# A change to a kernel

A Trainium2 kernel in Tile. Each change is traced through the code before it is run; then its result is given, and at the end why.

## The inputs

From the reference program:

~~~python
D_MODEL = 1024
BATCH = 1
SEQ = 256
DEPTH = 4
GRID_W = 64
CTX_LEN = 256
N_MIXERS = 3
D_FF = 4 * D_MODEL
RMS_EPS = 1e-6
ROPE_BASE = 10000.0
Q_BLOCK = 128
FOURIER_GROUPS = 4
DIFF_HEADS = D_MODEL // 128
DIFF_HEAD_DIM = D_MODEL // (2 * DIFF_HEADS)
DIFF_V_DIM = 2 * DIFF_HEAD_DIM
MLA_HEADS = 16
MLA_NOPE_DIM = 64
MLA_ROPE_DIM = 32
MLA_V_DIM = 64
MLA_Q_RANK = 256
MLA_KV_RANK = 128
MLA_DOWN = MLA_Q_RANK + MLA_KV_RANK + MLA_ROPE_DIM
N_FOURIER = (DEPTH + 2) // 3
N_DIFF = (DEPTH + 1) // 3
N_MLA = DEPTH // 3
DEPTH_2 = 2
N_META = 16
BLOCK = 128
EPS = 1e-6
D_INNER = 2 * D_MODEL
SSD_HEAD_DIM = 64
SSD_HEADS = D_INNER // SSD_HEAD_DIM
SSD_GROUPS = 8
SSD_HEADS_PER_GROUP = SSD_HEADS // SSD_GROUPS
SSD_STATE = 128
CONV_WIDTH = 4
CONV_DIM = D_INNER + 2 * SSD_GROUPS * SSD_STATE
ATTN_HEAD_DIM = 64
ATTN_Q_HEADS = D_MODEL // ATTN_HEAD_DIM
ATTN_KV_HEADS = ATTN_Q_HEADS // 4
ATTN_REP = ATTN_Q_HEADS // ATTN_KV_HEADS
D_ATTN = ATTN_Q_HEADS * ATTN_HEAD_DIM
def setup_inputs(seed=0):
    out = dict(first_inputs(seed))
    for name, value in second_inputs(seed + 1).items():
        if name != "x":
            out[name + "_2"] = value
    return out
def setup_inputs(seed=0):
    import zlib
    import numpy as np
    out = dict(_drawn_inputs(seed))
    spreads = {}
    factors = {'fourier_b': 4.533,
     'diff_lambda_q1': 8.0,
     'diff_subln_g': 4.603,
     'mla_q_norm_g': 8.0,
     'mla_kv_norm_g': 8.0,
     'norm1_g_2': 2.787,
     'b_gate_2': 8.0,
     'conv_b_2': 6.111,
     'd_skip_2': 30.722,
     'ssd_norm_g_2': 4.14,
     'q_norm_g_2': 8.0,
     'k_norm_g_2': 8.0,
     'sinks_2': 8.0}
    for name, (base, spread) in spreads.items():
        noise = np.random.default_rng([zlib.crc32(name.encode()), seed]).standard_normal(out[name].shape)
        drawn = base * np.exp(spread * noise) if base else spread * noise
        out[name] = jnp.asarray(drawn.astype(out[name].dtype))
    for name, factor in factors.items():
        out[name] = (out[name] * factor).astype(out[name].dtype)
    return out
~~~

## The kernel

This version passes the check below. Parts that the changes do not touch are left out, as marked.

~~~python
import math
from contextlib import ExitStack
from types import SimpleNamespace
import numpy as np
import concourse.bass as bass
import concourse.tile as tile
from concourse import mybir
F32 = mybir.dt.float32
F32R = mybir.dt.float32r
AF = mybir.ActivationFunctionType
ALU = mybir.AluOpType
AX = mybir.AxisListType
P = 128
D = 1024
KT = D // P
DEPTH = 4
NL = 256
NF = 512
GRID_W = 64
EPS = 1e-6
DEPTH2 = 2
NMETA = 16
L2 = NMETA + NL
DFF = 4096
MIXG = 4
SWAP16 = [(i + 16) % 32 for i in range(32)]
SWAP8 = [i ^ 8 for i in range(32)]
def _units(w, kt, cols):
    k, m = w.shape
    nk, nm = k // (kt * P), m // cols
    return np.ascontiguousarray(
        w.reshape(nk, kt, P, nm, cols).transpose(3, 0, 2, 1, 4)
    ).reshape(nm, nk, P, kt * cols)
def _vecT(v):
    return np.ascontiguousarray(v.reshape(-1, P).T)
def _rot_perm():
    f = np.arange(16)
    return np.concatenate([f, 32 + f, 16 + f, 48 + f])
def _constants():
# ... lines 40 to 86 left out
    c["rope_d"] = np.concatenate([np.tile(co, (2, 1)), np.tile(si, (2, 1))], axis=1)
    co, si = axial(32)
    c["rope_m"] = np.concatenate([np.tile(co, (4, 1)), np.tile(si, (4, 1))], axis=1)
# ... lines 90 to 94 left out
    c["rot"] = np.concatenate(
        [np.tile(co[pm], (2, 1)), np.tile(si[pm], (2, 1))], axis=1).astype(f32)
    NEG = f32(-1e30)
# ... lines 98 to 100 left out
    t2 = np.arange(144, 272)[:, None]
# ... lines 102 to 106 left out
def prep(inp):
    f = {k: np.asarray(v) for k, v in inp.items()}
    o = dict(_constants())
    o["xtok"] = np.concatenate([f["x"][0], f["ctx"][0]], axis=0).reshape(4, P, 2, 512).transpose(0, 2, 1, 3)
    o["cT"] = np.ascontiguousarray(
        np.stack([f["c"][0], f["c_ctx"]], axis=1).reshape(KT, P, 2).transpose(1, 0, 2)).reshape(P, 16)
# ... lines 113 to 159 left out
    for l in range(DEPTH2):
# ... lines 161 to 176 left out
        dtb = np.tile(f["dt_bias_2"][l], 4).reshape(P, 1)
        al = np.tile(f["a_log_2"][l], 4).reshape(P, 1)
        dsk = _vecT(np.repeat(f["d_skip_2"][l], 64))
        sg = _vecT(f["ssd_norm_g_2"][l])
        qg = np.tile(f["q_norm_g_2"][l][pm], 2).reshape(P, 1)
        kg = np.tile(f["k_norm_g_2"][l][pm], 2).reshape(P, 1)
# ... lines 183 to 195 left out
    mm = np.zeros((P, 16), np.float32)
# ... lines 197 to 201 left out
PACKS = {
# ... lines 203 to 207 left out
BOTH = [(0, 0, NL), (1, NL, NF)]
V2 = dict(cw=0, cb=128, dtb=160, al=161, dsk=162, sg=178, qg=194, kg=195, bg=196, sk=212)
class Body:
    def __init__(self, ctx, tc, I, out, upto=None, dump=None):
        self.ctx, self.tc, self.nc, self.I, self.out = ctx, tc, tc.nc, I, out
        self.upto, self.dump = upto, dump
        self.n = 0
    def nm(self, s):
        self.n += 1
        return f"{s}_{self.n}"
    def pool(self, name, bufs=1, psum=False, ctx=None):
        kw = dict(space=bass.MemoryType.PSUM) if psum else {}
        return (ctx or self.ctx).enter_context(self.tc.tile_pool(name=name, bufs=bufs, **kw))
    def consts(self, name, pool, eng, late=False):
        parts = PACKS[name]
        t = pool.tile([P, sum(n for _, n in parts)], F32, name=name)
        d = eng.dma_start(t, self.I[name])
        if late:
            self.tc.keep_in_program_order(d)
        res, c = {}, 0
        for k, n in parts:
            res[k] = t[:, c:c + n]
            c += n
        return res
    def mm(self, cols=512):
        return self.ps.tile([P, 512], F32, tag="mm", name=self.nm("mm"))
    def aux(self):
        return self.pa.tile([P, 512], F32, tag="aux", name=self.nm("aux"))
    def sm(self, cols, tag=None):
        t = self.sp.tile([P, 16], F32, tag="sm", name=self.nm("sm"))
        return t[:, :cols]
    def g(self, dt=F32):
        return self.gp.tile([P, self.gcols], dt, tag="g", name=self.nm("g"))
    def raw(self, ap, cols):
        r = self.wr.tile([P, 2048], F32, tag="raw", name=self.nm("raw"))
        self.nc.sync.dma_start(r[:, :cols], ap)
        return r
    def loadw(self, ap, kt, c, by="c"):
# ... lines 246 to 249 left out
        for i in range(2):
# ... lines 251 to 254 left out
            hi = self.wh.tile([P, 1024], F32R, tag="whi", name=self.nm("whi"))
            lo = self.wl.tile([P, 1024], F32R, tag="wlo", name=self.nm("wlo"))
# ... lines 257 to 262 left out
            def get(part, k, c0, c1):
                i = c0 // (c // 2)
                return halves[i][part][:, k, c0 - i * c // 2:c1 - i * c // 2]
        else:
            def get(part, k, c0, c1):
                i = k // (kt // 2)
                return halves[i][part][:, k - i * kt // 2, c0:c1]
        return get
    def mm3(self, ps, w, c0, c1, xs, first=True, last=True):
        mm = self.nc.tensor.matmul
        n = len(xs)
        for k in range(n):
            mm(ps, w(0, k, c0, c1), xs[k][0], start=first and k == 0, stop=False)
            mm(ps, w(0, k, c0, c1), xs[k][1], start=False, stop=False)
        for k in range(n):
            mm(ps, w(1, k, c0, c1), xs[k][0], start=False, stop=last and k == n - 1)
    def linear(self, aps, xs, n, evac, m0=0):
        for u, ap in enumerate(aps):
            w = self.loadw(ap, 8, 256)
            for j in range(2):
                ps = self.mm()
                self.mm3(ps[:, :n], w, j * P, j * P + P, xs)
                evac(m0 + 2 * u + j, ps)
                yield
    def linear_k(self, aps, xs, n, evac, m0=0):
        mm = self.nc.tensor.matmul
# ... lines 289 to 301 left out
        for i, ps in enumerate(pss):
            evac(m0 + i, ps)
        yield
    def pipe_begin(self, a, b, lag):
        self.pp = (a, b, lag, [])
    def pipe_feed(self, items, fill, rate):
        a, b, lag, q = self.pp
        due = 0.0
        for it in items:
            q.append((it, a(*it)))
            due += rate
            while due >= 1.0:
                next(fill, 0)
                due -= 1.0
            if len(q) > lag:
                it, r = q.pop(0)
                b(*it, r)
    def pipe_end(self, fill, rate):
        a, b, lag, q = self.pp
        while q:
            for _ in range(int(rate)):
                next(fill, 0)
            it, r = q.pop(0)
            b(*it, r)
    def pair(self, n):
        if 2 * n <= self.gcols:
            t = self.g(F32R)
            return t[:, :n], t[:, n:2 * n]
        return self.g(F32R)[:, :n], self.g(F32R)[:, :n]
    def split(self, src):
        nc = self.nc
        n = src.shape[-1]
        hi, lo = self.pair(n)
        nc.scalar.copy(hi, src)
        nc.vector.tensor_tensor(out=lo, in0=src, in1=hi.bitcast(F32), op=ALU.subtract)
        return hi, lo
    def rstd_of(self, ss, dst, scale):
# ... lines 339 to 341 left out
        v = self.tp.tile([P, 272], F32, tag="rv", name=self.nm("rv"), bufs=1)[:p, :n]
        t = self.tp.tile([P, 272], F32, tag="rt", name=self.nm("rt"), bufs=1)[:p, :n]
# ... lines 344 to 350 left out
    def norm_rstd(self, *sqs, scale=1.0 / D):
        nc = self.nc
        q = sqs[0].shape[-1] // 4
        ss = self.aux()
        for i, sq in enumerate(sqs):
            for g in range(4):
                nc.tensor.matmul(ss[32 * g:32 * g + 32, :q], self.ones[:, :32],
                                 sq[:, g * q:g * q + q], start=i == 0, stop=i == len(sqs) - 1)
        r = self.rp.tile([P, 272], F32, tag="r", name=self.nm("r"))
        self.rstd_of(ss[:, :q], r[:, :q], scale)
        return r
    def norm_bc(self, r, n):
        bc, q = self.aux(), n // 4
        for g in range(4):
            self.nc.tensor.matmul(bc[:, g * q:g * q + q], self.sel[:, g * P:g * P + P], r[:, :q],
                                  start=True, stop=True)
        return bc[:, :n]
    def rstd_bcast(self, sqs, n, scale):
        return self.norm_bc(self.norm_rstd(*sqs, scale=scale), n)
    def sumsq(self, xs, n):
        nc = self.nc
        acc = None
        for k, x in enumerate(xs):
            sq = self.tp.tile([P, 512], F32, tag="sq", name=self.nm("sq"), bufs=2)
# ... lines 375 to 377 left out
            else:
                a2 = self.tp.tile([P, 512], F32, tag="sqa", name=self.nm("sqa"), bufs=2)
# ... lines 380 to 382 left out
    def mod_land(self, uu, where):
# ... lines 384 to 388 left out
        if where in ("h", "l"):
            for i in range(2):
                pool, tag = (self.wh, "whi") if where == "h" else (self.wl, "wlo")
                t = pool.tile([P, 1024], F32R, tag=tag, name=self.nm(tag)).bitcast(F32)
                self.nc.sync.dma_start(t, ap[:, 1024 * i:1024 * i + 1024])
# ... lines 394 to 400 left out
    def mod_a(self, r):
        nc = self.nc
        ps = self.aux()
        for k in range(8):
            gq = k % 4
            nc.tensor.matmul(ps[32 * gq:32 * gq + 32, :256], self.silu_c[:, 32 * k:32 * k + 32],
                             r[k // 2][:, 256 * (k % 2):256 * (k % 2) + 256], start=k < 4, stop=k >= 4)
        sb = self.tp.tile([P, 512], F32, tag="sqa", name=self.nm("modsb"), bufs=2)
        nc.scalar.copy(sb[:, :256], ps[:, :256])
        return sb
# ... lines 411 to 416 left out
        t2 = self.sm(4)
# ... lines 418 to 424 left out
    def mod_units(self, units, dst, where="r"):
        prev = None
        for i, uu in enumerate(units):
            sb = self.mod_a(self.mod_land(uu, where[i % len(where)]))
            if prev:
                self.mod_b(*prev, dst)
            prev = (uu, sb)
            yield
        self.mod_b(*prev, dst)
# ... lines 434 to 449 left out
    def norm_scale(self, l, comp, gidx, mod):
        t = self.vp.tile([P, KT, 2], F32, tag="nsc", name=self.nm("nsc"), bufs=3)
        self.nc.vector.scalar_tensor_tensor(
            out=t, in0=mod[:, comp * 8:comp * 8 + 8, :], scalar=1.0,
            in1=self.gains[:, gidx * 8:gidx * 8 + 8].unsqueeze(2).to_broadcast([P, KT, 2]),
            op0=ALU.add, op1=ALU.mult)
        return t
    def modulate(self, streams, n, asc, mod, shc):
        nc = self.nc
        acc = self.sumsq([self.x[k][:, :n] for k in range(KT)], n)
        bc = self.rstd_bcast([acc], n, 1.0 / D)
        res = []
        for k in range(KT):
            hi, lo = self.pair(n)
            for s, c0, c1 in streams:
                self.mod_tile(k, s, c0, c1, bc[:, c0:c1], asc, mod[:, shc * 8 + k, s:s + 1], hi, lo)
            res.append((hi, lo))
        return res
    def resid(self, m, ps, streams, mod, gc):
        for s, c0, c1 in streams:
            self.nc.vector.scalar_tensor_tensor(
                out=self.x[m][:, c0:c1], in0=ps[:, c0:c1], scalar=mod[:, gc * 8 + m, s:s + 1],
                in1=self.x[m][:, c0:c1], op0=ALU.mult, op1=ALU.add)
    def norm_new(self, asc, mod, shc):
        nb = self.nb = SimpleNamespace(asc=asc, mod=mod, shc=shc, done=set(), bc={})
        nb.acc = self.tp.tile([P, 512], F32, tag="sqa", name=self.nm("sqa"), bufs=2)
        nb.hs = [self.pair(NF) for _ in range(KT)]
    def norm_add(self, m, c0, c1):
        nc, acc = self.nc, self.nb.acc
        if m == 0:
            nc.scalar.activation(acc[:, c0:c1], self.x[m][:, c0:c1], AF.Square)
            return
        sq = self.tp.tile([P, 512], F32, tag="sq", name=self.nm("sq"), bufs=2)
        nc.scalar.activation(sq[:, c0:c1], self.x[m][:, c0:c1], AF.Square)
        nc.vector.tensor_tensor(out=acc[:, c0:c1], in0=acc[:, c0:c1], in1=sq[:, c0:c1], op=ALU.add)
    def norm_mod(self, s, k):
        nb = self.nb
        if (s, k) in nb.done:
            return
        nb.done.add((s, k))
        _, c0, c1 = BOTH[s]
        self.mod_tile(k, s, c0, c1, nb.bc[s], nb.asc, nb.mod[:, nb.shc * 8 + k, s:s + 1], *nb.hs[k])
    def mod_tile(self, k, s, c0, c1, bc, asc, sh, hi, lo):
        nc = self.nc
        t = self.tp.tile([P, 512], F32, tag="t", name=self.nm("t"), bufs=2)
        nc.vector.scalar_tensor_tensor(
            out=t[:, c0:c1], in0=self.x[k][:, c0:c1], scalar=asc[:, k, s:s + 1],
            in1=bc, op0=ALU.mult, op1=ALU.mult)
        nc.scalar.activation(hi[:, c0:c1], t[:, c0:c1], AF.Identity, bias=sh)
        nc.vector.scalar_tensor_tensor(
            out=lo[:, c0:c1], in0=t[:, c0:c1], scalar=sh,
            in1=hi[:, c0:c1].bitcast(F32), op0=ALU.add, op1=ALU.subtract)
# ... lines 502 to 517 left out
        nb, mm = self.nb, self.nc.tensor.matmul
        ws = [self.loadw(ap, 8, 256) for ap in aps]
        pss = [self.mm() for _ in range(4)]
        def go(i, k, c0, c1):
            w, o = ws[i // 2], (i % 2) * P
            h, l = [t[:, c0:c1] for t in nb.hs[k]]
            mm(pss[i][:, c0:c1], w(0, k, o, o + P), h, start=k == 0, stop=False)
            mm(pss[i][:, c0:c1], w(0, k, o, o + P), l, start=False, stop=False)
            mm(pss[i][:, c0:c1], w(1, k, o, o + P), h, start=False, stop=k == 7)
# ... lines 527 to 546 left out
    def relu2(self, ps, n):
        nc = self.nc
        t = self.tp.tile([P, 512], F32, tag="t", name=self.nm("t"), bufs=2)
        nc.scalar.activation(t[:, :n], ps[:, :n], AF.Relu)
        s = self.tp.tile([P, 512], F32, tag="t2", name=self.nm("t2"), bufs=2)
        nc.scalar.activation(s[:, :n], t[:, :n], AF.Square)
        hi, lo = self.pair(n)
        nc.vector.tensor_copy(hi, s[:, :n])
        nc.vector.tensor_tensor(out=lo, in0=s[:, :n], in1=hi.bitcast(F32), op=ALU.subtract)
        return hi, lo
# ... lines 557 to 559 left out
            def ev(m, ps):
                hid[m] = self.relu2(ps, n)
# ... lines 562 to 577 left out
    def start(self, mod):
        nc, I = self.nc, self.I
        mm = nc.tensor.matmul
# ... lines 581 to 601 left out
        for s in range(2):
            ss = self.sm(4)
            for i in range(4):
                sq = self.tp.tile([P, 512], F32, tag="sq", name=self.nm("sq"), bufs=2)
# ... lines 606 to 655 left out
        sh16 = self.vp.tile([P, KT, 2], F32, tag="gb", name=self.nm("sh16"), bufs=2)
        nc.vector.tensor_scalar(out=sh16, in0=mod[:, 0:8, :], scalar1=16.0, scalar2=None, op0=ALU.mult)
        shh = self.vp.tile([P, KT, 2], F32R, tag="shh", name=self.nm("shh"), bufs=1)
        shl = self.vp.tile([P, KT, 2], F32R, tag="shl", name=self.nm("shl"), bufs=1)
# ... lines 660 to 674 left out
        for g in range(MIXG):
            for half in range(2):
# ... lines 677 to 686 left out
                q = self.tp.tile([P, 512], F32, tag="t2", name=self.nm("q"), bufs=2)
                nc.scalar.copy(q[:, :258], pq[1][:, :258])
                t = self.tp.tile([P, 512], F32, tag="t", name=self.nm("t"), bufs=2)
# ... lines 690 to 696 left out
        gb = self.vp.tile([P, KT, 2], F32, tag="gb", name=self.nm("gb"), bufs=2)
# ... lines 698 to 709 left out
        for m, ps in enumerate(pss):
# ... lines 711 to 714 left out
        def ev(m, ps, streams):
            evf(m, ps, streams)
            self.norm_add(m, *streams[0][1:])
# ... lines 718 to 724 left out
    def fourier_ev(self, mod, gb):
        nc = self.nc
        def ev(m, ps, streams):
            t = self.tp.tile([P, 512], F32, tag="t", name=self.nm("t"), bufs=2)
            for s, c0, cc in streams:
                nc.scalar.activation(t[:, c0:cc], ps[:, c0:cc], AF.Identity,
                                     bias=gb[:, m, s:s + 1], scale=mod[:, 16 + m, s:s + 1])
            c0, cc = streams[0][1], streams[-1][2]
            nc.vector.tensor_tensor(out=self.x[m][:, c0:cc], in0=self.x[m][:, c0:cc], in1=t[:, c0:cc], op=ALU.add)
        return ev
    def fourier(self, j, hs, streams, n, mod):
        nc = self.nc
        mm = nc.tensor.matmul
        gb = self.vp.tile([P, KT, 2], F32, tag="gb", name=self.nm("gb"), bufs=2)
# ... lines 739 to 796 left out
        def ev(m, ps):
            evf(m, ps, streams)
        yield from self.linear([self.I["fourier_w"][j, u] for u in range(4)], fs, n, ev)
    def rope_tile(self, ps, dst, cos, sin, r0, r1, n, mask):
        nc = self.nc
        sh = self.tp.tile([P, 512], F32, tag="t", name=self.nm("t"), bufs=2)
        t = self.tp.tile([P, 512], F32, tag="t2", name=self.nm("t2"), bufs=2)
        nc.vector.stream_shuffle(sh[r0:r1, :n], ps[r0:r1, :n], mask)
        nc.vector.tensor_tensor(out=t[r0:r1, :n], in0=ps[r0:r1, :n], in1=cos[r0:r1, :n], op=ALU.mult)
        nc.vector.tensor_tensor(out=sh[r0:r1, :n], in0=sh[r0:r1, :n], in1=sin[r0:r1, :n], op=ALU.mult)
        nc.vector.tensor_tensor(out=dst[r0:r1, :n], in0=t[r0:r1, :n], in1=sh[r0:r1, :n], op=ALU.add)
    def transpose_p(self, p, pts, qi):
        nc = self.nc
        ps = self.aux()
        for j in range(2 * len(pts)):
            nc.tensor.transpose(ps[:, j * P:j * P + P], p[:, j * P:j * P + P], self.ident)
        for i, pt in enumerate(pts):
            nc.scalar.copy(pt[:, :, qi * P:qi * P + P],
                           ps[:, 256 * i:256 * i + 256].rearrange("p (j q) -> p j q", q=P))
    def diff(self, mod, nxt):
        nc = self.nc
        I = self.I
# ... lines 819 to 822 left out
        pr = self.mixp.tile([P, 2, 64], F32, name="lampr")
        lv = lamv.rearrange("p (a b e) -> p a b e", a=2, b=2)
        nc.vector.tensor_tensor(out=pr, in0=lv[:, :, 0, :], in1=lv[:, :, 1, :], op=ALU.mult)
        l2 = self.mixp.tile([P, 2], F32, name="l2")
        nc.vector.tensor_reduce(out=l2, in_=pr, axis=AX.X, op=ALU.add)
        nc.scalar.activation(l2, l2, AF.Exp)
        nlam = self.mixp.tile([P, 1], F32, name="nlam")
        nc.vector.tensor_tensor(out=nlam, in0=l2[:, 1:2], in1=l2[:, 0:1], op=ALU.subtract)
        nc.vector.tensor_scalar(out=nlam, in0=nlam, scalar1=lam_init, scalar2=None, op0=ALU.subtract)
        sg = self.mixp.tile([P, 1], F32, name="sg")
# ... lines 833 to 835 left out
        def ev_rope(dst):
            def ev(m, ps):
                t = self.g()
                self.rope_tile(ps, t, cos, sin, 0, P, 256, SWAP16)
                nc.scalar.copy(t[:, 256:512], ps[:, 256:512])
                dst[m] = t
            return ev
        def kq(g):
            yield from self.linear([I["diff_w"][g]], hs, 512, ev_rope(ks), m0=2 * g)
            yield from self.linear([I["diff_w"][8 + g]], hs, 512, ev_rope(qs), m0=2 * g)
# ... lines 846 to 860 left out
        of, rr = {}, {}
# ... lines 862 to 904 left out
        def finish(g):
            ss = self.aux()
            for i in range(2):
                sq = self.tp.tile([P, 512], F32, tag="sq", name=self.nm("sq"), bufs=2)
# ... lines 909 to 912 left out
            r = self.rp.tile([P, 272], F32, tag="r", name=self.nm("r"))
            self.rstd_of(ss[:, :256], r[:, :256], 1.0 / P)
            for i in range(2):
# ... lines 916 to 919 left out
                t = self.tp.tile([P, 512], F32, tag="t", name=self.nm("t"), bufs=2)
# ... lines 921 to 923 left out
        def ev_kq0(m, ps):
            ev_rope(ks if m < 2 else qs)(m % 2, ps)
        def qkv(g):
            yield from kq(g)
            yield from val(g)
        def out(m, ps, streams=BOTH):
            if m == 0:
                nxt()
            self.resid(m, ps, streams, mod, 2)
            self.norm_add(m, streams[0][1], streams[-1][2])
# ... lines 934 to 956 left out
    def mla(self, streams, mod):
        nc = self.nc
        I = self.I
# ... lines 960 to 976 left out
        def nrm(ms, scale, n):
            bc = self.rstd_bcast([down[m][1][:, :n] for m in ms], n, scale)
            res = []
            for m in ms:
                t = self.tp.tile([P, 512], F32, tag="t", name=self.nm("t"), bufs=2)
                nc.vector.scalar_tensor_tensor(out=t[:, :n], in0=down[m][0][:, :n],
                                               scalar=self.mixv[:, 1 + m:2 + m], in1=bc[:, :n],
                                               op0=ALU.mult, op1=ALU.mult)
                res.append(self.split(t[:, :n]))
            return res
# ... lines 987 to 1014 left out
        def keys(hp):
            ps = self.mm()
            self.mm3(ps, wkv, hp * P, hp * P + P, kvn)
            for i in range(2):
                t = self.g()
                nc.scalar.copy(t[0:64, :512], ps[64 * i:64 * i + 64, :])
                nc.vector.tensor_copy(t[64:96, :512], down["kr"][64:96, :512])
                kn[2 * hp + i] = t
# ... lines 1023 to 1038 left out
            s = self.aux()
            nc.tensor.matmul(s, qn[h][:, qi * P:qi * P + P], kn[h][0:96, :512], start=True, stop=True)
            mx = self.sm(1)
            nc.vector.tensor_reduce(out=mx, in_=s, axis=AX.X, op=ALU.max)
            nm = self.sm(1)
            nc.vector.tensor_scalar(out=nm, in0=mx, scalar1=-scale, scalar2=None, op0=ALU.mult)
            p = self.g()
            ac = self.sm(1)
            nc.scalar.activation(p[:, :512], s, AF.Exp, bias=nm, scale=scale, accum_out=ac)
            r = self.sm(1)
            nc.vector.reciprocal(r, ac)
            nc.vector.tensor_scalar(out=p[:, :512], in0=p[:, :512], scalar1=r, scalar2=None, op0=ALU.mult)
            return p
        def values(h, qi, p):
            hp, i = h // 2, h % 2
            if qi == 0:
                pts[h] = [self.g()[:, :512].rearrange("p (j q) -> p j q", q=256) for _ in range(2)]
            self.transpose_p(p, pts[h], qi)
            if i == 1 and qi == 1:
                o = self.aux()
                for j in range(4):
                    for ii in range(2):
                        hf, e0 = (2 * hp + ii) // 8, ((2 * hp + ii) % 8) * 64
                        nc.tensor.matmul(o[64 * ii:64 * ii + 64, 0:256], vs[j, hf][:, e0:e0 + 64],
                                         pts[2 * hp + ii][j // 2][:, j % 2], start=j == 0, stop=j == 3)
                os_[hp] = self.split(o[:, :NL])
        def proj():
            for hp in range(1, 8):
                keys(hp)
                yield
                queries(hp)
                yield
        def out(m, ps):
            self.resid(m, ps, streams, mod, 2)
        keys(0)
        queries(0)
        pj = proj()
        wo = self.linear_k([I["mla_wo"][0], I["mla_wo"][1]], os_, NL, out)
        for hp in range(8):
            items = [(h, qi) for h in (2 * hp, 2 * hp + 1) for qi in range(2)]
            fill = pj if hp < 7 else wo
            if hp == 0:
                self.pipe_begin(scores, values, 2)
            self.pipe_feed(items, fill, 0.5 if hp < 7 else 1)
            yield
        self.pipe_end(wo, 1)
        self.drain(wo)
        yield from self.linear([I["mla_wo"][u] for u in (2, 3)], [os_[h] for h in range(8)], NL, out, m0=4)
    def run(self, gen, fill, rate, start=0, early=iter(())):
        due = 0.0
        for i, _ in enumerate(gen):
            if i >= 2:
                next(early, 0)
            if i < start:
                continue
            due += rate
            while due >= 1.0:
                next(fill, 0)
                due -= 1.0
    def chain(self, *gens):
        for g_ in gens:
            yield from g_
    def rows_silu(self):
        nc = self.nc
        nc.scalar.dma_start(self.silu_b, self.I["cB"][0:1].to_broadcast([P, 2 * D]))
        for i in range(4):
            v = self.silu_b[:, 512 * i:512 * i + 512]
            th = self.tp.tile([P, 512], F32, tag="t", name=self.nm("t"), bufs=2)
            nc.scalar.activation(th, v, AF.Tanh, scale=0.5)
            nc.vector.scalar_tensor_tensor(out=v, in0=th, scalar=1.0, in1=v, op0=ALU.add, op1=ALU.mult)
            nc.vector.tensor_scalar(out=v, in0=v, scalar1=0.5, scalar2=None, op0=ALU.mult)
    def drain(self, g):
        for _ in g:
            pass
    def dump_x(self, n):
        for k in range(KT):
            self.nc.sync.dma_start(self.dump[k][:, :n], self.x[k][:, :n])
    def setup(self):
        nc, I = self.nc, self.I
        self.cp = self.pool("cp")
        self.vp = self.pool("vp")
        self.sp = self.pool("sp", 16)
        self.wr = self.pool("wr", 3)
        self.wh = self.pool("wh", 5)
        self.wl = self.pool("wl", 5)
        self.tp = self.pool("tp", 2)
        self.rp = self.pool("rp", 3)
        self.ps = self.pool("ps", 4, psum=True)
        self.pa = self.pool("pa", 4, psum=True)
        k0 = self.consts("k0", self.cp, nc.sync)
        self.ident, self.gains, self.mixv = k0["ident"], k0["gains"], k0["mixv"]
        self.modb, self.cT, self.metaT = k0["mod_b"], k0["cT"], k0["metaT"]
        self.ones = self.cp.tile([P, 32], F32, name="ones")
        nc.vector.memset(self.ones, 1.0)
        self.eps = self.cp.tile([P, 1], F32, name="eps")
        nc.vector.memset(self.eps, EPS)
    def first(self):
        nc, I = self.nc, self.I
        with ExitStack() as ctx:
            self.x = [t[:, NMETA:] for t in self.xt]
            self.mixp = self.pool("mixp", ctx=ctx)
            self.gp = self.pool("gp", 38, ctx=ctx)
            self.gcols = 520
            mp = self.pool("modp", ctx=ctx)
            cT = self.cT
            self.silu_c = mp.tile([P, 256], F32, name="silu_c")
            nc.vector.memset(self.silu_c, 0.0)
            th = mp.tile([P, 16], F32, name="th_c")
            nc.scalar.activation(th, cT, AF.Tanh, scale=0.5)
            nc.vector.scalar_tensor_tensor(out=th, in0=th, scalar=1.0, in1=cT, op0=ALU.add, op1=ALU.mult)
            nc.vector.tensor_scalar(
                out=self.silu_c.rearrange("p (k c) -> p k c", c=32)[:, :, 0:2],
                in0=th.rearrange("p (k c) -> p k c", c=2), scalar1=0.5, scalar2=None, op0=ALU.mult)
            mods = [mp.tile([P, 48, 2], F32, name=f"mod{l}") for l in range(DEPTH)]
            for m_ in mods:
                nc.vector.memset(m_, 0.0)
            self.silu_b = mp.tile([P, 2 * D], F32, name="silu_b")
            self.junk = mp.tile([P, D], mybir.dt.bfloat16, name="junk")
            for l in range(DEPTH):
                n = NF if l < DEPTH - 1 else NL
                streams = BOTH if l < DEPTH - 1 else BOTH[:1]
                mod = mods[l]
                def nxt_mix(l=l):
                    self.norm_new(self.norm_scale(l + 1, 1, l + 1, mods[l + 1]), mods[l + 1], 0)
                if l == 0:
                    self.start(mod)
                    self.rows_silu()
                elif l == 1:
                    self.drain(self.diff(mod, lambda: self.norm_new(self.norm_scale(1, 4, 5, mods[1]), mods[1], 3)))
                elif l == 2:
                    self.drain(self.mla(BOTH[:1], mod))
                    n, streams = NL, BOTH[:1]
                else:
                    asc = self.norm_scale(l, 1, l, mod)
                    hs = self.modulate(streams, n, asc, mod, 0)
                    self.drain(self.fourier(l // 3, hs, streams, n, mod))
                if self.upto == (1, l, 0):
                    self.dump_x(n)
                    return False
                hs = None
                if l >= 2:
                    asc = self.norm_scale(l, 4, 4 + l, mod)
                    hs = self.modulate(streams, n, asc, mod, 3)
                if l == 0:
                    rows = self.mod_rows(1, (2,) * 6, mods[1])
                elif l == 1:
                    rows = self.chain(self.mod_rows(2, (2, 2, 1, 1, 1, 1), mods[2]),
                                      self.mod_rows(3, (1,) * 6, mods[3]))
                w2 = {(ch, i): I["mlp_w2"][l, ch, i] for ch in range(4) for i in range(4)}
                def ev(m, ps, st=None, mod=mod, streams=streams):
                    self.resid(m, ps, st or streams, mod, 5)
                    if st:
                        self.norm_add(m, st[0][1], st[-1][2])
                mlp = self.mlp_gen([I["mlp_w1"][l, u] for u in range(16)], w2, hs, n, ev, nxt_mix if l < 2 else None)
                self.run(mlp, rows, (0.5, 0.6, 0.3, 0)[l], 12,
                         self.mod_units([20, 21, 22, 23], mod) if l == 0 else iter(()))
                if l != 1:
                    self.drain(rows)
                if self.upto == (1, l, 1):
                    self.dump_x(n)
                    return False
            acc = self.sumsq([self.x[k][:, :NL] for k in range(KT)], NL)
            bc = self.rstd_bcast([acc], NL, 1.0 / D)
            for k in range(KT):
                nc.vector.scalar_tensor_tensor(out=self.x[k][:, :NL], in0=self.x[k][:, :NL],
                                               scalar=self.gains[:, 64 + k:65 + k], in1=bc[:, :NL],
                                               op0=ALU.mult, op1=ALU.mult)
        return True
    def norm2(self, gidx):
        nc = self.nc
        acc = self.sumsq(self.x, L2)
        bc = self.rstd_bcast([acc], L2, 1.0 / D)
        res = []
        for k in range(KT):
            t = self.tp.tile([P, 512], F32, tag="t", name=self.nm("t"), bufs=2)
            nc.vector.scalar_tensor_tensor(out=t[:, :L2], in0=self.x[k],
                                           scalar=self.gains[:, gidx * 8 + k:gidx * 8 + k + 1],
                                           in1=bc[:, :L2], op0=ALU.mult, op1=ALU.mult)
            res.append(self.split(t[:, :L2]))
        return res
    def dt_path(self, hs, l, v):
        nc, I = self.nc, self.I
        mm = nc.tensor.matmul
        S = {}
        n = L2
        w = self.loadw(I["w_dt"][l], 8, 128, by="k")
        ps = self.mm()
# ... lines 1226 to 1249 left out
        for j, (c0, cn) in enumerate(((0, 128), (128, 128), (256, 16))):
            nc.tensor.transpose(pt[0:cn, 64 * j:64 * j + 64], dd[0:64, c0:c0 + cn], self.ident[0:64, 0:64])
            a = self.sc.tile([P, 64], F32, tag=f"dT{j}", name=self.nm("dT"))
# ... lines 1253 to 1255 left out
        ps = self.aux()
# ... lines 1257 to 1261 left out
        cs = self.sc.tile([P, 96], F32, tag="cs", name=self.nm("cs"))
# ... lines 1263 to 1265 left out
        csc = self.sc.tile([16, 32], F32, tag="csc", name=self.nm("csc"))
        nc.vector.tensor_scalar(out=csc, in0=ps[0:16, 96:128], scalar1=-1.0, scalar2=None, op0=ALU.mult)
        self.dT, self.cs, self.csc = dT, cs, csc
    def conv(self, m, ps):
        nc = self.nc
        t = self.tp.tile([P, 512], F32, tag="t", name=self.nm("t"), bufs=2)
# ... lines 1272 to 1278 left out
        th = self.tp.tile([P, 512], F32, tag="t2", name=self.nm("t2"), bufs=2)
# ... lines 1280 to 1282 left out
    def w416(self):
        return self.sc.tile([P, 416], F32, tag="w416", name=self.nm("w416"), bufs=6)
    def ssd_group(self, g, xs, B, C, zs, us):
        nc = self.nc
        mm = nc.tensor.matmul
# ... lines 1288 to 1291 left out
        for j, (c0, cn) in enumerate(((0, 128), (128, 128), (256, 16))):
# ... lines 1293 to 1295 left out
            t = self.xd.tile([cn, 256], F32, tag=f"xdt{j}", name=self.nm("xdt"))
# ... lines 1297 to 1300 left out
        cb2 = self.sc.tile([16, 16], F32, tag="cb2", name=self.nm("cb2"), bufs=2)
# ... lines 1302 to 1308 left out
        def decays(pr):
            es = []
            for i in range(2):
# ... lines 1312 to 1319 left out
                e2 = self.sc.tile([16, 16], F32, tag="e2", name=self.nm("e2"), bufs=5)
# ... lines 1321 to 1360 left out
        if g % 4 == 0:
            self.ss = self.pa.tile([P, 512], F32, tag="aux", name=self.nm("ss"))
        for pr in range(2):
            m = 2 * g + pr
            tt(out=us[m], in0=us[m], in1=zs[pr], op=ALU.mult)
            sq = self.tp.tile([P, 512], F32, tag="sq", name=self.nm("sq"), bufs=2)
# ... lines 1367 to 1369 left out
        if g % 4 == 3:
            r = self.rp.tile([P, 272], F32, tag="r", name=self.nm("r"))
# ... lines 1372 to 1387 left out
    def qk_ev(self, v, dst):
        nc = self.nc
        mm = nc.tensor.matmul
        grp = []
        def ev(m, ps):
            if not grp:
                self.qss = self.pa.tile([P, 512], F32, tag="aux", name=self.nm("qss"))
# ... lines 1395 to 1397 left out
            sq = self.tp.tile([P, 512], F32, tag="sq", name=self.nm("sq"), bufs=2)
# ... lines 1399 to 1404 left out
            r = self.rp.tile([P, 272], F32, tag="r", name=self.nm("r"))
# ... lines 1406 to 1416 left out
    def attention(self, qt, kt, vT, os_, fill, rate):
        nc = self.nc
        mm = nc.tensor.matmul
# ... lines 1420 to 1422 left out
        for nm_, c0, cn in (("a", 16, 128), ("b", 144, 128), ("m", 0, 16)):
# ... lines 1424 to 1426 left out
            t = self.sc.tile([cn, 256], F32, tag="v" + nm_, name=self.nm("v"))
# ... lines 1428 to 1434 left out
        sm3 = self.sc.tile([16, 8, 2, 16], F32, tag="sm3", name=self.nm("sm3"))
# ... lines 1436 to 1461 left out
                mm(s1[:, 0:144], qt[t][r, 16:144], kk[r, 0:144], start=True, stop=True)
                mm(s2[:, 0:272], qt[t][r, 144:272], kk[r, 0:272], start=True, stop=True)
                sm_ = self.w416()
                for c0, cn, s in ((0, 144, s1), (144, 272, s2)):
                    nc.vector.tensor_tensor_reduce(
                        out=sm_[:, c0:c0 + cn], in0=s[:, 0:cn], in1=self.amask[:, c0:c0 + cn], scale=1.0,
                        scalar=-3.0e38, op0=ALU.add, op1=ALU.max,
                        accum_out=mx[:, 2 * i + (c0 > 0):2 * i + (c0 > 0) + 1])
                sms.append(sm_)
            skb = sk[:, 2 * t:2 * t + 2].unsqueeze(2).to_broadcast([P, 2, 2])
            m = self.sm(4)
            m3 = m.rearrange("p (a b) -> p a b", b=2)
            nc.vector.scalar_tensor_tensor(out=m3, in0=mx.rearrange("p (a b) -> p a b", b=2), scalar=scale,
                                           in1=skb, op0=ALU.mult, op1=ALU.max)
            se = self.sm(4)
            nc.vector.tensor_tensor(out=se.rearrange("p (a b) -> p a b", b=2), in0=skb, in1=m3, op=ALU.subtract)
            nm = self.sm(4)
            nc.vector.tensor_scalar(out=nm, in0=m, scalar1=-1.0, scalar2=None, op0=ALU.mult)
            ac = self.sm(4)
            for i in range(2):
                for b, (c0, cn) in enumerate(((0, 144), (144, 272))):
                    c = 2 * i + b
                    nc.scalar.activation(sms[i][:, c0:c0 + cn], sms[i][:, c0:c0 + cn], AF.Exp,
                                         bias=nm[:, c:c + 1], scale=scale, accum_out=ac[:, c:c + 1])
            nc.scalar.activation(se, se, AF.Exp)
            rc = self.sm(4)
            nc.vector.tensor_tensor(out=rc, in0=ac, in1=se, op=ALU.add)
            nc.vector.reciprocal(rc, rc)
            for i in range(2):
                for b, (c0, cn) in enumerate(((0, 144), (144, 272))):
                    c = 2 * i + b
                    nc.vector.tensor_scalar(out=sms[i][:, c0:c0 + cn], in0=sms[i][:, c0:c0 + cn],
                                            scalar1=rc[:, c:c + 1], scalar2=None, op0=ALU.mult)
            return sms
        def apply(t, sms):
            o = self.mm()
            pas, pms = [], []
            for i in range(2):
                p = sms[i]
                ta, tm = self.aux(), self.aux()
                nc.tensor.transpose(ta[:, 0:128], p[:, 16:144], self.ident)
                nc.tensor.transpose(ta[:, 128:256], p[:, 160:288], self.ident)
                nc.tensor.transpose(ta[:, 256:384], p[:, 288:416], self.ident)
                nc.tensor.transpose(tm[0:16, 0:16], sm3[:, t, i, :], self.ident[0:16, 0:16])
                nc.tensor.transpose(tm[0:16, 16:144], p[:, 0:16], self.ident)
                nc.tensor.transpose(tm[0:16, 144:272], p[:, 144:160], self.ident)
                pa = self.sc.tile([P, 384], F32, tag="pta", name=self.nm("pta"), bufs=2)
                nc.scalar.copy(pa, ta[:, 0:384])
                pmm = self.sc.tile([16, 272], F32, tag="ptm", name=self.nm("ptm"), bufs=2)
                nc.vector.tensor_copy(pmm, tm[0:16, 0:272])
                pas.append(pa)
                pms.append(pmm)
            for j in range(3):
                for i in range(2):
                    r = slice(64 * i, 64 * i + 64)
                    kv = 2 * (t // 4) + i
                    kc = slice(64 * kv, 64 * kv + 64)
                    if j == 0:
                        mm(o[r, 0:272], va["m"][:, kc], pms[i], start=True, stop=False)
                    elif j == 1:
                        mm(o[r, 16:272], va["a"][:, kc], pas[i][:, 0:256], start=False, stop=False)
                    else:
                        mm(o[r, 144:272], va["b"][:, kc], pas[i][:, 256:384], start=False, stop=True)
            os_[t] = self.split(o[:, :L2])
        self.pipe_begin(probs, apply, 1)
        self.pipe_feed([(t,) for t in range(8)], fill, rate)
        self.pipe_end(fill, int(rate))
        yield
    def second(self):
        nc, I = self.nc, self.I
        n = L2
        with ExitStack() as ctx:
            kp = self.pool("k2", ctx=ctx)
            k2 = self.consts("k2", kp, nc.sync)
            self.tri, self.stri, self.hsel, self.selh = k2["tri"], k2["stri"], k2["hsel"], k2["selh"]
            self.rot, self.amask, self.mmask = k2["rot"], k2["amask"], k2["mmask"][0:16]
            self.onesq = self.tri[:, 128:144]
            self.identb = kp.tile([P, P], mybir.dt.bfloat16, name="identb")
            nc.vector.tensor_copy(self.identb, self.ident)
            self.maskb = kp.tile([P, P], mybir.dt.bfloat16, name="maskb")
            nc.vector.tensor_scalar(out=self.maskb, in0=self.tri[:, 0:128], scalar1=-1.0, scalar2=1.0e30,
                                    op0=ALU.add, op1=ALU.mult)
            self.gp = self.pool("g2", 54, ctx=ctx)
            self.gcols = L2
            self.xd = self.pool("xd", 2, ctx=ctx)
            self.sc = self.pool("sc", 1, ctx=ctx)
            for l in range(DEPTH2):
                self.vec = self.sc.tile([P, 228], F32, tag="vec", name=self.nm("vec"))
                nc.sync.dma_start(self.vec, I["vec2"][l])
                def v(nm_, cnt):
                    return self.vec[:, V2[nm_]:V2[nm_] + cnt]
                self.sgh = self.sc.tile([P, 16], F32, tag="sgh", name=self.nm("sgh"))
                nc.vector.tensor_scalar(out=self.sgh, in0=v("sg", 16), scalar1=0.5, scalar2=None, op0=ALU.mult)
                bgh = self.sc.tile([P, 16], F32, tag="bgh", name=self.nm("bgh"))
                nc.vector.tensor_scalar(out=bgh, in0=v("bg", 16), scalar1=0.5, scalar2=None, op0=ALU.mult)
                hs = self.norm2(11 + l)
                W = I["w_in"][l]
                self.cwh = self.sc.tile([P, 160], F32, tag="cwh", name=self.nm("cwh"))
                nc.vector.tensor_scalar(out=self.cwh, in0=self.vec[:, 0:160], scalar1=0.5, scalar2=None, op0=ALU.mult)
                def ev_g3(m, ps):
                    g, j = m // 6, m % 6
                    if j < 2:
                        grp[g, j] = self.conv(2 * g + j, ps)
                    elif j < 4:
                        grp[g, j] = self.conv((16 if j == 2 else 24) + g, ps)
                    else:
                        th = self.tp.tile([P, 512], F32, tag="t2", name=self.nm("t2"), bufs=2)
                        nc.scalar.activation(th[:, :n], ps[:, :n], AF.Tanh, scale=0.5)
                        o = self.g()[:, :n]
                        nc.vector.scalar_tensor_tensor(out=o, in0=th[:, :n], scalar=1.0, in1=ps[:, :n],
                                                       op0=ALU.add, op1=ALU.mult)
                        grp[g, j] = o
                grp = {}
                self.ssr = {}
                yield from self.linear_k([W[0], W[1]], hs, n, ev_g3)
                self.dt_path(hs, l, v)
                lg = self.linear([W[u] for u in range(2, 24)], hs, n, ev_g3, m0=4)
                next(lg)
                next(lg)
                yield
                vT = {}
                def ev_v(m, ps):
                    t = self.g()[:, :n]
                    nc.scalar.copy(t, ps[:, :n])
                    vT[m] = t
                us, mg, gates, os_ = {}, {}, {}, {}
                def sd(kc, ys):
                    def ev(m, ps):
                        if kc == 0:
                            mg[m] = self.g()[:, :n]
                            nc.scalar.copy(mg[m], ps[:, :n])
                        else:
                            nc.vector.tensor_tensor(out=mg[m], in0=mg[m], in1=ps[:, :n], op=ALU.add)
                    return self.linear([I["w_sd"][l, u, kc] for u in range(4)], ys, n, ev)
                def ev_g(m, ps):
                    t = self.g()[:, :n]
                    nc.scalar.activation(t, ps[:, :n], AF.Tanh, bias=bgh[:, m:m + 1], scale=0.5)
                    if m < 8:
                        nc.vector.scalar_tensor_tensor(out=mg[m], in0=t, scalar=1.0, in1=mg[m],
                                                       op0=ALU.add, op1=ALU.mult)
                    else:
                        gates[m] = t
                fill = iter(())
                for g in range(8):
                    if g == 4:
                        fill = sd(0, self.ssd_norm(0, us))
                    sg_ = self.ssd_group(g, (grp[g, 0], grp[g, 1]), grp[g, 2], grp[g, 3], (grp[g, 4], grp[g, 5]), us)
                    for _ in range(4):
                        next(sg_, 0)
                        next(lg, 0)
                        next(fill, 0)
                        next(lg, 0)
                        next(fill, 0)
                    self.drain(sg_)
                    yield
                self.drain(fill)
                qk = {}
                yield from self.linear([W[u] for u in range(24, 29)], hs, n, self.qk_ev(v, qk))
                yield from self.linear([W[29]], hs, n, ev_v)
                sd1 = sd(1, self.ssd_norm(1, us))
                lgt = self.linear([W[u] for u in range(30, 38)], hs, n, ev_g)
                def chain(*gens):
                    for g_ in gens:
                        yield from g_
                fill = chain(sd1, lgt)
# ... lines 1627 to 1629 left out
                def ev_a(m, ps):
                    t = self.tp.tile([P, 512], F32, tag="t", name=self.nm("t"), bufs=2)
                    nc.vector.scalar_tensor_tensor(out=t[:, :n], in0=gates[8 + m], scalar=1.0, in1=ps[:, :n],
                                                   op0=ALU.add, op1=ALU.mult)
                    nc.vector.tensor_tensor(out=t[:, :n], in0=t[:, :n], in1=mg[m], op=ALU.add)
                    ms[m] = self.split(t[:, :n])
                yield from self.linear([I["w_ad"][l, u] for u in range(4)], [os_[t] for t in range(8)], n, ev_a)
                def ev_o(m, ps):
                    nc.vector.scalar_tensor_tensor(out=self.x[m], in0=ps[:, :n], scalar=0.5, in1=self.x[m],
                                                   op0=ALU.mult, op1=ALU.add)
# ... lines 1640 to 1644 left out
                def ev_m(m, ps):
                    nc.vector.tensor_tensor(out=self.x[m], in0=self.x[m], in1=ps[:, :n], op=ALU.add)
# ... lines 1647 to 1653 left out
    def build(self):
        nc, I = self.nc, self.I
        self.setup()
        xp = self.pool("xp")
        self.xt = [xp.tile([P, NMETA + NF], F32, name=f"x{k}") for k in range(KT)]
        for k in range(KT):
# ... lines 1660 to 1667 left out
def kernel(**inputs):
# ... lines 1669 to 1672 left out
    I = {k: nc.dram_tensor(f"in_{k}", list(a.shape), F32, kind="ExternalInput").ap() for k, a in arrays.items()}
    out = nc.dram_tensor("out_0", [KT, P, NL], F32, kind="ExternalOutput").ap()
    with tile.TileContext(nc) as tc:
        with ExitStack() as ctx:
            Body(ctx, tc, I, out).build()
    r = run_bass_kernel_spmd(nc, [{f"in_{k}": a for k, a in arrays.items()}], core_ids=[0])
    y = r.results[0]["out_0"].reshape(D, NL)
    return np.ascontiguousarray(y.T).reshape(1, NL, D)
~~~

## The check

Each version is built for the chip and then run in the instruction-level simulator with its race detector on. The run must end, and the outputs must be finite and agree with the reference within bounds. A version can fail by a data race, a semaphore race, a deadlock, NaN or inf, wrong values, a read of memory that it has not written, or a refusal by the build. The simulator fills memory that was never written with NaN and refuses most reads of bytes that still belong to an earlier tile. Tile gives a tile its slot at its first write; tiles of one tag take their slots in the order in which the code first writes them, while other ready work may be reordered; a deadlock over slots is found when the kernel is built. The race detector takes semaphore waits and drains, with what follows from them, as order. Queue order serves between TensorE's matmuls and transposes, except in the row-tile case below; on another engine it does not order a compute instruction's write after an earlier compute instruction's read, whatever the distance. It also counts as data races, when nothing orders them, two engines on one PSUM bank and 32-partition quadrant, reads included; two matmuls from different row tiles of one tiling mode into one bank and quadrant; and two Pool instructions in which different Q7 cores both read or both write the same 16 partitions, the cores being counted from each operand's start partition. A wait on an engine's compute instruction covers its earlier compute instructions. Most reads of SBUF or PSUM bytes last written under another tensor's name are refused, padding included.

## Change 1, to the kernel above

~~~diff
--- before.py
+++ after.py
@@ -1118,7 +1118,7 @@
         self.cp = self.pool("cp")
         self.vp = self.pool("vp")
         self.sp = self.pool("sp", 16)
-        self.wr = self.pool("wr", 3)
+        self.wr = self.pool("wr", 5)
         self.wh = self.pool("wh", 5)
         self.wl = self.pool("wl", 5)
         self.tp = self.pool("tp", 2)
@@ -1137,7 +1137,7 @@
         with ExitStack() as ctx:
             self.x = [t[:, NMETA:] for t in self.xt]
             self.mixp = self.pool("mixp", ctx=ctx)
-            self.gp = self.pool("gp", 38, ctx=ctx)
+            self.gp = self.pool("gp", 32, ctx=ctx)
             self.gcols = 520
             mp = self.pool("modp", ctx=ctx)
             cT = self.cT
@@ -1541,7 +1541,7 @@
             self.maskb = kp.tile([P, P], mybir.dt.bfloat16, name="maskb")
             nc.vector.tensor_scalar(out=self.maskb, in0=self.tri[:, 0:128], scalar1=-1.0, scalar2=1.0e30,
                                     op0=ALU.add, op1=ALU.mult)
-            self.gp = self.pool("g2", 54, ctx=ctx)
+            self.gp = self.pool("g2", 40, ctx=ctx)
             self.gcols = L2
             self.xd = self.pool("xd", 2, ctx=ctx)
             self.sc = self.pool("sc", 1, ctx=ctx)
~~~

### Trace

1. Hunk 1: pool `wr` (tag "raw", [P, 2048] F32, 8192 bytes per partition) goes from 3 to 5 buffers. Hunk 2: pool `gp` in `first` (tag "g", [P, 520], 4 bytes each) goes from 38 to 32. Hunk 3: pool `g2` in `second` (tag "g", [P, 272]) goes from 54 to 40. No instruction, semaphore or PSUM bank changes.

2. Space. `wr` grows by 2 * 8192 = 16384 bytes. In `first`, one slot holds 520 * 4 = 2080 bytes, a multiple of 32, so 6 fewer frees 12480. Net growth is 3904 bytes. In `second`, one slot is 1088 bytes, 14 fewer frees 15232, net growth 1152. Both are small. Fixed pools: `wh` and `wl` 5 * 4096 each = 40960, `wr` 40960, `xp` 8 * 528 * 4 = 16896, `gp` 66560, `tp` four tags of two 2048 = 16384 plus rv, rt 2176, `rp` 3264, `modp` 8192 + 2048 + 1024 + 1536 + small. That gives about 200.1 KB of the roughly 208 KiB (212992 bytes) that the Trainium skill's SBUF page calls usable, before `cp` (PACKS unseen), `vp`, `sp`, `mixp`. The total cannot be formed.

3. Slots in `first`: does any phase hold more than 32 g tiles live? `pair(n)` takes one tile if 2n <= 520, else two. For n = 512, `norm_new` runs `nb.hs = [self.pair(NF) for _ in range(KT)]`, which is 16 tiles. These stay live until the consumer linear has read them.

4. Layer 1, `diff`: `hs` holds 16 tiles (8 hi, 8 lo, read by all `linear([I["diff_w"][g]], hs, 512, ...)`). `ev_rope` adds one g tile per m: `kq(g)` makes two keys and two queries. Values for a group add more in an unseen `val`. Scores add p tiles, and `pts` tiles. The hs of 16 plus group tiles 4 + 4, with two groups pipelined, gives around 24 to 32, and outputs `of` accumulate: 8 heads, n = 512, each split into pairs of two tiles, up to 16. The output's form is in left-out lines, where `finish` handles `[:, :256]` with `ss[:, :256]`.

5. Correction to step 4: `finish` uses `self.rstd_of(ss[:, :256], r[:, :256], 1.0 / P)`, the 512 columns of two heads gathered in quarters into a quarter-row layout, so the exact output widths are unseen. Output is over BOTH (512 columns), as `out(m, ps, streams=BOTH)` shows, so hi and lo for each head take 1024 columns, two slots of 520.

6. Then `out` calls `nxt()` at m == 0: `norm_new` names 16 more tiles by `self.pair(NF)`. They get slots only at `mod_tile`'s first writes, after the norm. The 16 output tiles are read by the output projection's matmuls; 16 + 16 = 32 can fit, if nothing else lives.

7. MLP for l < 2: nb.hs 16 tiles live through all 16 `mlp_w1` units, since each unit reads all k. `relu2` calls `self.pair(n)` with n = 512: two tiles per hidden m. A chunk has 8 hidden tiles (w2 is by `(ch, i)`, 4 chunks of 1024 rows), so 16 tiles. Is 16 + 16 = 32 enough? Chunk ch+1's first hidden pair would be the 33rd and 34th tiles; it waits until chunk ch's w2 matmuls release hid. If w2 of chunk ch is issued before w1 of ch+1 no cycle arises; if the code emits w1 units of ch+1 before w2 of ch ends, its evacuation needs slots that only later w2 matmuls free, while PSUM buffers `ps` (4) hold results. That order lies in left-out `mlp_gen`, so it is not decided. The author's 32 matches exactly 16 + 16.

8. `mla`, NL = 256 queries: pairs are one tile each. hs 16 (512 wide), `down` tiles, kvn 2 (512 wide), `kn` two per hp, qn, p, `pts` 2 per head, vs 8 (j, hf), os_ up to 8. Peak around 32, with hs dead once `down` is formed; near the limit but not evidently over.

9. `second`, 40 slots of 272: `pair(272)`: 544 > 272, so two tiles, hs = 16. hs lives until the last `lgt` linear (`W[30..37]`), which the code feeds through `attention` as fill. `us` has 16 tiles (2g + pr), `vT` and qk follow. Before attention: `fill = sd(0, ...)` at g == 4 makes `mg` 8 tiles. `ssd_norm(0, us)` splits us[0..7] into 16 tiles if through `pair`, unseen. At g = 7 the printed demands are hs 16, us[8..15] 8, mg 8, grp 6: 38, plus ys of sd(0) that fill still reads, up to 16, and next group's tiles ahead.

10. After the loop: hs 16, mg 8, us[8..15] 8, so 32. `qk_ev` then fills eight q tiles plus at least two k tiles (10 from `W[24..28]`, two per unit), then `ev_v` writes two vT. 16 + 8 + 8 + 10 + 2 = 44 > 40. Does anything free us first? us[8..15] is read by `ssd_norm(1, us)`, called in code after `W[29]`; even as a split it must write new tiles first. hs is still read by `lgt`, later in code; `mg` is read by `ev_a`, qk and vT by `attention`. The 41st tile's writer waits on releases that lie behind it in tag order. At 54 slots this fits.

11. Ranking: the slot shortage of step 10 rests mostly on printed lines, and holds on every schedule unless qk uses another pool. The space growth is smaller a risk. The forecast is a deadlock over slots found at build.

Verdict before the run: it deadlocks (chance of passing: 6 in 100).

### Result

The version deadlocked.

~~~text
DeadlockException: Deadlock detected!
Tile vec_4761_24970 (needed by I-24971, InstDMACopy from kernel.py::1550) is waiting for a slot of tag 'vec' of pool 'sc' (bufs=1); all of that tag's slots are held by vec_3203_16921.
Tile g_3629_19030 (needed by I-19032, InstTensorTensor from kernel.py::336) is waiting for a slot of tag 'g' of pool 'g2' (bufs=40); all of that tag's slots are held by g_3227_16979, g_3228_16980, g_3230_16985, g_3231_16986, g_3233_16991, g_3234_16992, g_3236_16997, g_3237_16998, g_3239_17003, g_3240_17004, g_3242_17009, g_3243_17010, g_3245_17015, g_3246_17016, g_3248_17021, g_3249_17022, g_3447_18087, g_3503_18368, g_3507_18402, g_3510_18415, g_3525_18504, g_3535_18551, g_3538_18580, g_3562_18677, g_3566_18711, g_3581_18785, g_3585_18819, g_3588_18832, g_3596_18871, g_3599_18900, g_3601_1891 [cut]
Tile mm_3699_19360 (needed by I-19361, InstMatmult from kernel.py::275) is waiting for a slot of tag 'mm' of pool 'ps' (bufs=4); all of that tag's slots are held by mm_3670_19166, mm_3676_19227, mm_3689_19294, mm_3697_19333.
Tile t2_3690_19319 (needed by I-19320, InstActivation from kernel.py::1569) is waiting for a slot of tag 't2' of pool 'tp' (bufs=2); all of that tag's slots are held by t2_3664_19153, t2_3675_19224.
Tile whi_3707_19429 (needed by I-19431, InstTensorCopy from kernel.py::259) is waiting for a slot of tag 'whi' of pool 'wh' (bufs=5); all of that tag's slots are held by whi_3666_19158, whi_3668_19162, whi_3687_19290, whi_3693_19325, whi_3695_19329.
Tile raw_3853_20154 (needed by I-20155, InstDMACopy from kernel.py::243) is waiting for a slot of tag 'raw' of pool 'wr' (bufs=5); all of that tag's slots are held by raw_3706_19427, raw_3715_19471, raw_3733_19589, raw_3742_19633, raw_3771_19786.
If the tiles on a line above must be live at the same time, raise bufs= for their tag or give some of them another tag.
  line 1675, in kernel: with tile.TileContext(nc) as tc:
~~~

## Trying a fix

Tag `g` of pool `g2` has all 40 slots held while `g_3629_19030` waits in `split`; the list is cut, and the other lines wait behind it. The step 10 shortage is real, but this one likely comes earlier. `hs` holds 16. Before group 4, `lg` has advanced 2 + 4 * 8 = 34 outputs, to m = 37, so m 24 to 37 are 14 tiles; `us` has 8: 38. `ssd_norm(0, us)` likely adds 8 pairs and frees 8 `us`: 46, before `mg`. The line `self.pool("g2", 40, ctx=ctx)` set it off. A repair needs the proven 54 slots without 16384 more bytes. Nothing in the message names `gp`, so 32 stays. Scoping `wr` per phase keeps five raw buffers in `first` and pays for 54 in `second` with three.

~~~diff
--- before.py
+++ after.py
@@ -1119,5 +1119,4 @@
         self.vp = self.pool("vp")
         self.sp = self.pool("sp", 16)
-        self.wr = self.pool("wr", 5)
         self.wh = self.pool("wh", 5)
         self.wl = self.pool("wl", 5)
@@ -1138,4 +1137,5 @@
             self.x = [t[:, NMETA:] for t in self.xt]
             self.mixp = self.pool("mixp", ctx=ctx)
+            self.wr = self.pool("wr1", 5, ctx=ctx)
             self.gp = self.pool("gp", 32, ctx=ctx)
             self.gcols = 520
@@ -1542,5 +1542,6 @@
             nc.vector.tensor_scalar(out=self.maskb, in0=self.tri[:, 0:128], scalar1=-1.0, scalar2=1.0e30,
                                     op0=ALU.add, op1=ALU.mult)
-            self.gp = self.pool("g2", 40, ctx=ctx)
+            self.wr = self.pool("wr2", 3, ctx=ctx)
+            self.gp = self.pool("g2", 54, ctx=ctx)
             self.gcols = L2
             self.xd = self.pool("xd", 2, ctx=ctx)
~~~

`second` gets back the passing kernel's counts, 54 and 3, so its slots and bytes match that version. `first` keeps 5 and 32, a growth of 16384 - 12480 = 3904 bytes, and no line of the message waits there. The new risks are a use of `self.wr` in left-out lines outside both phases, and the moved pool's bytes passing between phases, which Tile orders as it does for the other scoped pools. Both weigh little. Chance of passing: 87 in 100.

The patched version passed the check.

The run confirms that 54 `g2` slots remove the stall, and that five raw buffers with `gp` at 32 build in `first`; it was not run on a chip. The patch cures the fault. It gives up the smaller `g2` and, in `second`, the two extra raw buffers. The count of 38 took left-out `conv` and `us` tiles for `g` tiles. Whether fewer than 54 slots, or a shared `wr` of 5, would serve was not tested.

## Why change 1 failed

The check's statement decides it: tiles of one tag take their slots in the order in which the code first writes them. A waiting write therefore never gets a slot when the release of every held slot needs, directly or through other tiles, a tile of that tag that is first written behind the waiting write. `hs` is read until the `lgt` linear, and group 4's `xs` and `zs` tiles are released after the splits. Before the change, 54 slots covered that demand.

On a chip. The build stops while the instructions are being ordered, so no program exists and nothing reaches a chip.

The trace in hindsight. The forecast was right, and the pool and tag were right, but the place was likely wrong. Step 10 decided it, with a stall after the group loop at "44 > 40" once `qk_ev` and `ev_v` have written; the message shows an earlier one, at a `split` subtract while `ev_g3` still has a tile waiting, likely `ssd_norm(0, us)` at `g == 4`.

Step 9 came near but is false in "next group's tiles ahead" at g = 7: `range(8)` ends there and no group follows. It is also false in "ys of sd(0) that fill still reads" at g = 7: `sd(0, ...)` has eight outputs and each group calls `next(fill, 0)` eight times, so its matmuls are all issued during group 4.

Steps 4, 5, 7 and 8 rested on left-out lines. The patched version passed with 32 slots in `gp`, so those phases fit, and with five raw buffers in `first`, so the space that step 2 could not total suffices there. Five in `second` beside 54 `g2` slots were not run.

To carry over. When a pool's `bufs` is cut, count the tiles of the tag live at each eager call such as `ssd_norm`, including those that a filler generator like `lg` has pulled ahead, and see whether their releases need a tile that comes later in the tag's order.
